# A change to a kernel

A Trainium2 kernel in Tile for eight cores. Each change is traced through the code before it is run; then its result is given, and at the end why.

## The inputs

From the reference program:

~~~python
D_MODEL = 1024
BATCH = 1
SEQ = 256
DEPTH = 2
N_BRANCH = 4
BRANCH_WIDTH = 256
SGU_HEADS = 4
SGU_HEAD_DIM = BRANCH_WIDTH // SGU_HEADS
SGU_CHUNK = 128
CONV_WIDTH = 3
POOL_WINDOWS = (2, 4, 8, 16)
POOL_GROUPS = len(POOL_WINDOWS)
POOL_GROUP_DIM = BRANCH_WIDTH // POOL_GROUPS
GLA_HEADS = 4
GLA_DK = 32
GLA_DV = BRANCH_WIDTH // GLA_HEADS
GLA_RANK = 16
GLA_TAU = 16.0
GLA_CHUNK = 64
D_FF = 2816
N_EXPERTS = 8
TOP_K = 2
EPS = 1e-6
A_COLS = 2 * BRANCH_WIDTH
B_COLS = 3 * BRANCH_WIDTH
C_COLS = BRANCH_WIDTH
D_COLS = 2 * GLA_HEADS * GLA_DK + 2 * GLA_HEADS * GLA_DV + GLA_RANK
G_COLS = N_BRANCH * D_MODEL
IN_COLS = A_COLS + B_COLS + C_COLS + D_COLS + G_COLS
SPLITS = (A_COLS, A_COLS + B_COLS, A_COLS + B_COLS + C_COLS, A_COLS + B_COLS + C_COLS + D_COLS)
N_DENSE = (DEPTH + 1) // 2
N_MOE = DEPTH // 2
kernel_name = "hybrid_gated_multimixer_moe_trunk"
~~~

The reference program's inputs, by name, type and shape, before any split over the cores:

~~~text
x: bfloat16 [1, 256, 1024]
norm_mix: bfloat16 [2, 1024]
w_in: bfloat16 [2, 1024, 6416]
b_gate: bfloat16 [2, 4, 1024]
sgu_w: bfloat16 [2, 4, 128, 128]
sgu_b: bfloat16 [2, 4, 128]
sgu_norm: bfloat16 [2, 256]
conv_w: bfloat16 [2, 3, 256]
conv_b: bfloat16 [2, 256]
pool_w: bfloat16 [2, 4, 64, 64]
pool_scale: bfloat16 [2, 256]
gla_wg2: bfloat16 [2, 16, 128]
gla_bg: bfloat16 [2, 128]
gla_norm: bfloat16 [2, 64]
branch_proj: bfloat16 [2, 4, 256, 1024]
w_out: bfloat16 [2, 1024, 1024]
norm_ffn: bfloat16 [2, 1024]
ffn_w1: bfloat16 [1, 1024, 2816]
ffn_w3: bfloat16 [1, 1024, 2816]
ffn_w2: bfloat16 [1, 2816, 1024]
moe_router: bfloat16 [1, 1024, 8]
moe_w1: bfloat16 [1, 8, 1024, 2816]
moe_w3: bfloat16 [1, 8, 1024, 2816]
moe_w2: bfloat16 [1, 8, 2816, 1024]
final_norm: bfloat16 [1024]
~~~

## The kernel

This version passes the check below. Parts that the changes do not touch are left out, as marked.

~~~python
import ml_dtypes
import numpy as np
import concourse.bass as bass
from concourse import mybir
BF = mybir.dt.bfloat16
HF = mybir.dt.float16
F32 = mybir.dt.float32
ACT = mybir.ActivationFunctionType
OP = mybir.AluOpType
AX = mybir.AxisListType
GROUPS = [list(range(8))]
EPS = 1e-6
SH = ("core_a", "core_b", "hbm")
S, D, F = 256, 1024, 2816
FL = F // 8
CAP = 128
A0, B0, C0, D0, G0 = 0, 512, 1280, 1536, 2320
ET = mybir.EngineType
I32 = mybir.dt.int32
def input_shard_spec():
    return {
        "norm_ffn": (None, SH),
# ... lines 23 to 40 left out
    ident = (p == f).astype(np.float32)
    ones = np.ones((128, 128), np.float32)
    upper = (p <= f).astype(np.float32)
    iota = np.broadcast_to(np.arange(256)[None, :], (128, 256))
# ... lines 45 to 56 left out
def kernel(tc, ins, outs):
    nc = tc.nc
    with tc.manual_schedule(engines={ET.SP, ET.PE, ET.Activation, ET.DVE, ET.Pool}):
        _kernel(tc, nc, ins, outs[0])
def _kernel(tc, nc, ins, out):
# ... lines 62 to 64 left out
    sp, act, pe, dve, pool_e = nc.sync, nc.scalar, nc.tensor, nc.vector, nc.gpsimd
    def dep(a, b, sync=False):
        cls = mybir.DependencyClass.Sync if sync else mybir.DependencyClass.NoSync
        tc.add_manual_dep(a.ins, b.ins.name, mybir.DependencyInfo(cls, mybir.DependencyReason.DATA), reason="order")
    def flip(q):
        return q + 1 - (q % 2) * 2
    import contextlib
    with contextlib.ExitStack() as st:
        cpool = st.enter_context(tc.sbuf_pool(name="cpool", bufs=1))
        wpool = st.enter_context(tc.sbuf_pool(name="wpool", bufs=1))
        apool = st.enter_context(tc.sbuf_pool(name="apool", bufs=1))
        tpool = st.enter_context(tc.sbuf_pool(name="tpool", bufs=1))
        tf = st.enter_context(tc.sbuf_pool(name="tf", bufs=12))
        tb = st.enter_context(tc.sbuf_pool(name="tb", bufs=7))
        psum = st.enter_context(tc.psum_pool(name="psum", bufs=8))
        def ps(name, dtype=F32):
            return psum.tile([128, 512 if dtype == F32 else 1024], dtype, name=name, tag="ps")
        def tft(name):
            return tf.tile([128, S], F32, name=name, tag="tf")
        stream = []
        LEAD = 1.8
        def wdma(out_, in_, us, gate=True):
            d = sp.dma_start(out=out_, in_=in_)
            if gate:
                t, j = 0.0, len(stream) - 1
                while j >= 0 and t < LEAD:
                    t += stream[j][1]
                    j -= 1
                if j >= 0:
                    dep(d, stream[j][0], sync=True)
            stream.append((d, us))
            return d
        def load_branch_w(l):
            w = ins["w_in"][l].rearrange("(k p) n -> p k n", p=128)
            wb = wpool.tile([128, 8, 448], BF, name=f"wb{l}", tag="wb")
            pool_e.memset(wb[:, :, 144:160], 0.0)
            def ld(a, z, src, n=None):
                wdma(wb[:, :, a:z], w[:, :, src if n is None else bass.ds(src, n)], 0.73 if z - a > 32 else 0.45, l > 0)
# ... lines 103 to 117 left out
        def load_gate_w(l):
            w = ins["w_in"][l].rearrange("(k p) n -> p k n", p=128)
            wg = wpool.tile([128, 4, 8, 128], BF, name=f"wg{l}", tag="wg")
            for i in range(4):
                for j in range(2):
                    load_small(1)
                    wdma(
                        wg[:, i, 4 * j : 4 * j + 4], w[:, 4 * j : 4 * j + 4, bass.ds(pid_s * 128 + (G0 + i * D), 128)], 0.73
                    )
            return wg
        def load_proj_w(l):
            wp = wpool.tile([128, 8, 128], BF, name=f"wp{l}", tag="wp")
            for i in range(4):
                wdma(wp[32 * i : 32 * i + 32], ins["branch_proj"][l, i].rearrange("(r c) n -> c r n", c=32), 0.36)
            return wp
        def load_out_w(l):
            t = wpool.tile([128, 8, 128], BF, name=f"wo{l}", tag="wo")
            v_ = ins["w_out"][l].rearrange("(k p) n -> p k n", p=128)
            return t, [(t[:, 4 * j : 4 * j + 4], v_[:, 4 * j : 4 * j + 4], 0.73) for j in range(2)]
        x_tok = apool.tile([128, 2, D], BF, name="x_tok", tag="big1")
        const = cpool.tile([128, const_np.shape[1]], HF, name="const")
# ... lines 139 to 143 left out
        ident = const[:, 0:128]
        ones = const[:, 128:256]
        upper = const[:, 256:384]
        onup = const[:, 128:384].rearrange("p (a t) -> p a t", a=2)
        iota = const[:, 384:640]
        rep4 = const[:, 640:768]
        mh = cpool.tile([128, 2], F32, name="mh")
        dve.memset(mh[:], -0.5)
        warm = cpool.tile([128, 1], F32, name="warm")
        dve.memset(warm[:], 0.0)
        zer = cpool.tile([128, S], F32, name="zer")
        dve.memset(zer[:], 0.0)
        rown = cpool.tile([8, 128], BF, name="rown")
        act.dma_start(out=rown[:], in_=ins["norm_mix"][0].rearrange("(k p) -> k p", p=128))
        rowa = cpool.tile([10, 128], BF, name="rowa")
        rowb = cpool.tile([12, 128], BF, name="rowb")
        rowc = cpool.tile([5, 128], BF, name="rowc")
        wb, wg, wp, wo = [None, None], [None, None], [None, None], [None, None]
        wg2 = cpool.tile([16, 2, 32], BF, name="wg2")
        band = cpool.tile([128, 2, 256], HF, name="band")
        sgw = cpool.tile([128, 2, 128], BF, name="sgw")
        sgb = cpool.tile([1, 2, 128], BF, name="sgb")
        sgn = cpool.tile([128, 2, 32], BF, name="sgn")
        pw = cpool.tile([64, 2, 32], BF, name="pw")
        rt = cpool.tile([128, 8], BF, name="rt")
        oh8 = cpool.tile([128, 8], HF, name="oh8")
        x_own = apool.tile([128, 2, 128], BF, name="x_own")
        wg2r = cpool.tile([16, 2, 4, 32], BF, name="wg2r")
        cx = cpool.tile([128, S + 2], HF, name="cx")
        cs = cpool.tile([128, 2], F32, name="cs")
        halfc = cpool.tile([128, 2, 32], BF, name="halfc")
        ident32 = cpool.tile([128, 128], F32, name="ident32")
        ones32 = cpool.tile([128, 128], F32, name="ones32")
# ... lines 177 to 211 left out
        def load_small(n):
            with nc.allow_non_contiguous_dma(reason="small parameter loads"):
                for _ in range(min(n, len(small))):
                    o_, i_ = small.pop(0)
                    sp.dma_start(out=o_, in_=i_)
# ... lines 217 to 220 left out
        zdum = zer[:].bitcast(HF)
        def keep_warm(n):
            p = ps("pdum")
            for _ in range(n):
                pe.matmul(p[:, 0:512], zdum[:, 0:128], zdum[:, 0:512], start=True, stop=True)
        act.activation(warm[:], warm[:], ACT.Softplus)
        keep_warm(8)
        identb = cpool.tile([128, 128], BF, name="identb")
# ... lines 229 to 231 left out
        g0f = cpool.tile([128, 8], F32, name="g0f")
        dve.tensor_copy(g0f[:], pta[:, 0:8])
        ss0 = cpool.tile([128, 2], F32, name="ss0")
        junk = apool.tile([128, D], BF, name="junk", tag="junk")
        act.activation(junk[:], x_tok[:, 0], ACT.Square, accum_out=ss0[:, 0:1])
        act.activation(junk[:], x_tok[:, 1], ACT.Square, accum_out=ss0[:, 1:2])
        hT = apool.tile([128, 8, S], HF, name="hT0", tag="xa")
# ... lines 239 to 249 left out
        def make_r(name, ss):
            r = tpool.tile([128, 6], F32, name=f"r_{name}", tag="r4")
            dve.tensor_scalar(r[:, 0:2], ss, 1.0 / D, EPS, OP.mult, OP.add)
            pool_e.tensor_tensor(r[:, 0:2], r[:, 0:2], mh[:], OP.pow)
            dve.tensor_scalar(r[:, 4:6], ss, EPS / D, EPS * EPS, OP.mult, OP.add)
            dg = None
            if name != "f0":
                dg = tft(f"dg_{name}")
                dve.tensor_scalar(dg[:, 0:128], ident32[:], r[:, 0:1], None, OP.mult)
                act.activation(dg[:, 128:256], ident32[:], ACT.Copy, scale=r[:, 1:2])
            dve.tensor_tensor(r[:, 2:4], r[:, 0:2], r[:, 0:2], OP.mult)
            return r, dg
        def make_prb(name, dg):
            p = ps(f"prb_{name}")
            pe.matmul(p[:, 0:S], ones32[:], dg[:], start=True, stop=True)
            return p
        def make_rb(name, p):
            rb = tpool.tile([128, S], F32, name=f"rb_{name}", tag="rb")
            act.copy(rb[:], p[:, 0:S])
            return rb
        class Group:
            def __init__(self, *outs):
                self.outs = outs
                self.block = tc.collective(replica_groups=GROUPS, shared_outs=[o[:] for o in outs], sems=len(outs))
                self.cc = self.block.__enter__()
            def send(self, i, src, pat):
                if pat.startswith("all"):
                    return self.cc.remote_dma_broadcast_einops(
                        self.outs[i][:].rearrange("p r f -> p (r f)"),
                        src[:].rearrange("p r f -> p (r f)"),
                        remote_sem=self.cc.sems[i],
                        rearrange="R p (S f) -> S p (R f)",
                    )
                return self.cc.remote_dma_broadcast_einops(self.outs[i][:], src, remote_sem=self.cc.sems[i], repeat=pat)
            def wait(self, i, inc):
                self.cc.wait_inc(self.cc.sems[i], inc, acquire=[self.outs[i][:]])
                return self.outs[i]
            def allgather(self, i, src):
                return self.wait(i, self.send(i, src, "R p f -> S p R f"))
            def alltoall(self, i, src):
                return self.wait(i, self.send(i, src, "all"))
            def close(self):
                self.block.__exit__(None, None, None)
        def dest(name, tag, f=S, dtype=HF):
            return apool.tile([128, 8, f], dtype, name=name, tag=tag)
        def dest_s(name, w_=1):
            return apool.tile([128, 8, 2, w_], F32, name=f"ssa_{name}", tag=f"ssa{w_}")
        spin = cpool.tile([128, 1], F32, name="spin")
        def norm_exchange(name, gcol, grp, base, route=False, sums_first=False, warmers=8):
            xg = tb.tile([128, S], HF, name=f"xg_{name}", tag="tb")
            dve.tensor_scalar(xg[:], xres[:], pf[:, gcol : gcol + 1], None, OP.mult)
            sq = tb.tile([128, S], BF, name=f"sq_{name}", tag="tb")
# ... lines 302 to 305 left out
            if route:
# ... lines 307 to 311 left out
                xg = tpool.tile([128, 2, 128], HF, name="xtk")
# ... lines 313 to 316 left out
            ss1 = tpool.tile([128, 2, w_], F32, name=f"ss1_{name}", tag="ss1")
            sums = dve.tensor_copy(ss1[:], p1v)
            pat = "R p n f -> S p n R f" if route else "R p f -> S p R f"
            def send_x():
                return grp.send(base, xg[:], pat)
            def send_s():
                return grp.send(base + 1, ss1[:], "R p n f -> S p R n f")
            if route or sums_first:
                i1 = send_s()
                i0 = send_x()
                ssa = grp.wait(base + 1, i1)
                pool_e.memset(spin[:], 0.0)
                xa = grp.wait(base, i0)
            else:
                i0 = send_x()
                i1 = send_s()
                xa = grp.wait(base, i0)
                pool_e.memset(spin[:], 0.0)
                ssa = grp.wait(base + 1, i1)
            grp.close()
            ss = tpool.tile([128, 2, w_], F32, name=f"ss_{name}", tag="ss")
# ... lines 338 to 341 left out
        scT = cpool.tile([128, 2, S], HF, name="scT")
        sgwT, cdiag = [None, None], [None, None]
        C_G2, C_GG = 2.0 * 0.7978845608028654 * 0.044715, 1.0 / 0.044715
        def prep_bias():
            ptb = ps("ptb", BF)
            pe.transpose(ptb[:, 0:10], rowa[:], identb[0:10, 0:10])
            hbs = cpool.tile([128, 10], F32, name="hbs")
            dve.tensor_scalar(hbs[:, 0:2], ptb[:, 0:2], -1.0, None, OP.mult)
            dve.tensor_scalar(hbs[:, 2:10], ptb[:, 2:10], 0.5, None, OP.mult)
            return hbs
        pf = cpool.tile([128, 17], F32, name="pf")
        def prep_branch():
# ... lines 354 to 358 left out
            cd = cpool.tile([128, 6, 32], BF, name="cdiag")
# ... lines 360 to 365 left out
            t = cpool.tile([128, 2, 128], BF, name="sgwT")
# ... lines 367 to 375 left out
        def prep_gains():
            ptb = ps("ptd", BF)
            pe.transpose(ptb[:, 0:5], rowc[:], identb[0:5, 0:5])
            dve.tensor_copy(pf[:, 12:17], ptb[:, 0:5])
        hbs = xres = None
        def mixer(l, hT, r, dg, grp):
            nonlocal hbs, xres
            b, g = wb[l], wg[l]
            def tgroup(name, lhs, m):
                p = ps(name)
                for k in range(8):
                    pe.matmul(p[0:m, 0:S], lhs(k), hT[:, k], start=(k == 0), stop=(k == 7))
                return p
            y = apool.tile([128, S], HF, name=f"y{l}", tag="y")
            sg = apool.tile([128, 4, S], HF, name=f"sg{l}", tag="sg")
# ... lines 391 to 397 left out
            kq = tb.tile([128, S], HF, name=f"kq{l}", tag="tb")
# ... lines 399 to 403 left out
            glr = tpool.tile([16, S], HF, name=f"glr{l}", tag="glr")
# ... lines 405 to 415 left out
            def pv_mm(n):
                for k in range(8):
                    pe.matmul(
                        pvv[:, n], hT[:, k, n * 128 : n * 128 + 128], b[:, k, 256:448], start=(k == 0), stop=(k == 7)
                    )
# ... lines 421 to 437 left out
            vz = tpool.tile([128, 2, 128], HF, name=f"vz{l}", tag="vz")
# ... lines 439 to 441 left out
            vq = tpool.tile([128, 2, 64], F32, name=f"vq{l}", tag="vq")
# ... lines 443 to 447 left out
            gv = tpool.tile([128, 2, 64], HF, name=f"gv{l}", tag="gv")
# ... lines 449 to 459 left out
            v2 = tpool.tile([128, 2, 64], F32, name=f"v2{l}", tag="v2")
            dve.scalar_tensor_tensor(v2[:], vq[:], 1.0, v, OP.add, OP.mult)
            nv = tpool.tile([128, 2], F32, name=f"nv{l}", tag="nv")
            nrm = tpool.tile([128, 2], F32, name=f"nrm{l}", tag="nrm")
            jk = tpool.tile([128, 64], F32, name=f"jk{l}", tag="jk")
            uq = tft(f"uq{l}")
            def gate_mm(i):
                return tgroup(f"pgate{l}_{i}", lambda k: g[:, i, k], 128)
            def gate_part(i, p, ks):
                for k in ks:
                    pe.matmul(p[:, 0:S], g[:, i, k], hT[:, k], start=(k == 0), stop=(k == 7))
            def gate_ev(i, p):
                gs = tft(f"gs{l}_{i}")
                dve.tensor_tensor(gs[:], p[:, 0:S], rb[:], OP.mult)
                c = 2 + 4 * l + i
                act.activation(sg[:, i], gs[:], ACT.Tanh, scale=0.5, bias=hbs[:, c : c + 1])
            pg0 = gate_mm(0)
            pcs = []
            for n in range(4):
                pc = ps(f"pc{l}_{n}")
                pcs.append(pc)
                for s_ in range(n // 2 + 1):
                    m_ = 64 if n % 2 == 0 and s_ == n // 2 else 128
                    pe.matmul(
# ... lines 484 to 486 left out
                        start=True,
                        stop=True,
                        tile_position=(32 * n, 0),
                    )
            dve.tensor_tensor(scT[0:64, 0, 0:64], pcs[0][0:64, 0:64], upper[0:64, 0:64], OP.mult)
            dve.tensor_tensor(scT[:, 0, 64:128], pcs[1][:, 0:64], upper[:, 64:128], OP.mult)
            act.copy(scT[:, 0, 128:192], pcs[2][:, 0:64])
            for n in range(2):
# ... lines 495 to 498 left out
            )
            dve.tensor_tensor(scT[0:64, 1, 128:192], pcs[2][0:64, 64:128], upper[0:64, 0:64], OP.mult)
            dve.tensor_scalar(nv[:], nv[:], 1.0 / 256, EPS, OP.mult, OP.add)
            pool_e.tensor_tensor(nv[:], nv[:], mh[:], OP.pow)
            th = tft(f"th{l}")
            act.activation(th[:], p1s[:], ACT.Tanh, scale=0.5)
            pg1 = ps(f"pgate{l}_1")
            gate_part(1, pg1, range(4))
            pm = ps(f"pm{l}")
            for n in range(2):
                pe.matmul(pm[0:32, n * 128 : n * 128 + 128], ones[0:1, 0:32], sgb[:, l], start=(n == 0), stop=False)
            po = ps(f"po{l}")
            pe.matmul(po[:, 0:64], scT[:, 0, 0:128], gv[:, 0], start=True, stop=True)
            pe.matmul(po[:, 64:128], scT[:, 0, 128:256], gv[:, 0], start=True, stop=False)
            pe.matmul(po[:, 64:128], scT[:, 1, 128:256], gv[:, 1], start=False, stop=True)
            for n in range(2):
                act.activation(jk[:], po[:, n * 64 : n * 64 + 64], ACT.Square, accum_out=nrm[:, n : n + 1])
            dve.scalar_tensor_tensor(uq[0:32], uq[0:32], C_GG, p1s[0:32], OP.add, OP.mult)
            dve.scalar_tensor_tensor(nrm[:], nrm[:], 1.0 / 64, r[:, 4:6], OP.mult, OP.add)
            pool_e.tensor_tensor(nrm[:], nrm[:], mh[:], OP.pow)
            act.activation(th[0:32], uq[0:32], ACT.Tanh, scale=C_G2 / 2)
            pcv = ps(f"pcv{l}")
            for i in range(3):
# ... lines 522 to 528 left out
            pl = tpool.tile([64, S], HF, name=f"pl{l}", tag="pl")
            act.copy(pl[:], pp[0:64, 0:S])
            vn = tpool.tile([128, 2, 32], HF, name=f"vn{l}", tag="vn")
            for n in range(2):
                dve.scalar_tensor_tensor(vn[:, n], v2[:, n, 0:32], nv[:, n : n + 1], sgn[:, l], OP.mult, OP.mult)
            dve.scalar_tensor_tensor(y[32:64], pcv[32:64, 0:S], pf[32:64, l : l + 1], p1s[64:96], OP.add, OP.mult)
            for n in range(2):
                pe.matmul(pm[0:32, n * 128 : n * 128 + 128], vn[:, n], sgwT[l], start=False, stop=(n == 1))
            ur = tft(f"ur{l}")
            dve.scalar_tensor_tensor(ur[:], th[:], 1.0, p1s[:], OP.add, OP.mult)
            on = tpool.tile([128, 2, 32], HF, name=f"on{l}", tag="on")
            for n in range(2):
                act.activation(on[:, n], po[:, n * 64 : n * 64 + 32], ACT.Copy, scale=nrm[:, n : n + 1])
            gate_part(1, pg1, range(6, 7))
            pp2 = ps(f"pp2{l}")
            pe.matmul(pp2[64:96, 0:S], pw[:, l], pl[:], start=True, stop=True, tile_position=(0, 64))
            gate_part(1, pg1, range(7, 8))
            pg2 = ps(f"pgate{l}_2")
            gate_part(2, pg2, range(2))
            po2 = ps(f"po2{l}")
            for n in range(2):
                pe.matmul(po2[96:128, n * 128 : n * 128 + 128], on[:, n], ident, start=True, stop=True, tile_position=(0, 96))
            act.activation(y[64:96], pp2[64:96, 0:S], ACT.Copy, scale=pf[64:96, 8 + l : 9 + l])
            dve.tensor_scalar(ur[96:128], ur[96:128], pf[96:128, 10 + l : 11 + l], 0.5, OP.mult, OP.mult)
            dve.scalar_tensor_tensor(y[0:32], pm[0:32, 0:S], UFAC, ur[0:32], OP.mult, OP.mult)
# ... lines 554 to 559 left out
            for i in range(2, 4):
                dve.tensor_scalar(sg[:, i], sg[:, i], 1.0, None, OP.add)
            if l:
                mload(4, done)
            ya = grp.allgather(0, y[:])
            pj = [ps(f"pproj{l}_{i}") for i in range(4)]
            for rr in range(8):
                for i in range(4):
                    pe.matmul(
                        pj[i][:, 0:S],
                        wp[l][32 * i : 32 * i + 32, rr],
                        ya[32 * i : 32 * i + 32, rr],
                        start=(rr == 0),
                        stop=(rr == 7),
                        tile_position=(32 * i, 0),
                    )
            mm = [tb.tile([128, S], HF, name=f"m{l}_{i}", tag="tb") for i in range(4)]
            for i in range(2, 4):
                act.copy(mm[i][:], pj[i][:, 0:S])
            for i in range(2):
                dve.scalar_tensor_tensor(mm[i][:], sg[:, i], 1.0, pj[i][:, 0:S], OP.add, OP.mult)
            for i in range(2, 4):
                dve.tensor_tensor(mm[i][:], mm[i][:], sg[:, i], OP.mult)
            dve.tensor_tensor(mm[0][:], mm[0][:], mm[1][:], OP.add)
            dve.tensor_tensor(mm[2][:], mm[2][:], mm[3][:], OP.add)
            mg = tb.tile([128, S], HF, name=f"mg{l}", tag="tb")
            done = dve.tensor_tensor(mg[:], mm[0][:], mm[2][:], OP.add)
            if l:
                mload(3, done)
            if l == 0:
                xres = apool.tile([128, S], F32, name="xres")
                pt = ps("ptx", BF)
                for n in range(2):
                    pe.transpose(pt[:, n * 128 : n * 128 + 128], x_own[:, n], identb[:])
                act.copy(xres[:], pt[:, 0:256])
                prep_gains()
            keep_warm(8)
            pd = ps("pdum")
            for _ in range(10):
                pe.matmul(pd[:, 0:S], zdum[:, 0:128], mg[:], start=True, stop=True)
            ma = grp.allgather(1, mg[:])
            pw_ = ps(f"pwo{l}")
            for rr in range(8):
                pe.matmul(pw_[:, 0:S], wo[l][:, rr], ma[:, rr], start=(rr == 0), stop=(rr == 7))
            dve.scalar_tensor_tensor(xres[:], pw_[:, 0:S], 0.5, xres[:], OP.mult, OP.add)
        UFAC = 0.5
        w1 = wpool.tile([128, 8, FL], BF, name="w1", tag="fw1")
        w3 = wpool.tile([128, 8, FL], BF, name="w3", tag="fw3")
# ... lines 608 to 614 left out
        w2r = wpool.tile([128, 3, D], BF, name="w2r", tag="fw2")
# ... lines 616 to 618 left out
        def fload(n):
            for _ in range(min(n, len(fq))):
                wdma(*fq.pop(0))
        mw1 = wpool.tile([128, 8, F], BF, name="mw1")
        mw3 = wpool.tile([128, 8, F], BF, name="mw3")
# ... lines 624 to 634 left out
        def mload(n, after=None):
            for _ in range(min(n, len(mlist))):
                d = wdma(*mlist.pop(0))
                if after is not None:
                    dep(d, after, sync=True)
                    after = None
        r0, dg0 = make_r("x", ss0[:])
        pool_e.memset(scT[:], 0.0)
        with nc.allow_non_contiguous_dma(reason="small parameter loads"):
            gq.dma_start(out=rowc[0:2], in_=ins["norm_mix"][:, bass.ds(pid_g * 128, 128)])
            gq.dma_start(out=rowc[2:4], in_=ins["norm_ffn"][:, :])
            gq.dma_start(out=rowc[4:5], in_=ins["final_norm"].rearrange("(o p) -> o p", o=1))
            gq.dma_start(out=rt[:], in_=ins["moe_router"][0][bass.ds(pid_g * 128, 128)])
            gq.dma_start(out=oh8[:], in_=const_d[bass.ds(pid_g, 1), 0:8].rearrange("l c -> (l c)").partition_broadcast(128))
        wo[0], wol = load_out_w(0)
        for t in wol:
            wdma(*t)
        fload(100)
        wb[1] = load_branch_w(1)
        grp = Group(dest("ya0", "ya"), dest("ma0", "ma"), dest("xa_f0", "big1"), dest_s("f0"))
        mixer(0, hT, r0, dg0, grp)
        xa, _, r, dg = norm_exchange("f0", 14, grp, 2, warmers=5)
        grp = Group(dest("fin", "ya"), dest("xa_m1", "xa"), dest_s("m1"))
        rh = tpool.tile([128, 4], F32, name="rh")
        dve.tensor_scalar(rh[:], r[:, 0:4], 0.5, None, OP.mult)
        def ffn_mm(n, w):
            p = ps("pff")
            for k in range(8):
                pe.matmul(p[:, 0:FL], xa[:, k, n * 128 : n * 128 + 128], w[:, k], start=(k == 0), stop=(k == 7))
            return p
        fth = apool.tile([128, 2, FL], F32, name="fth", tag="ma")
        fav = apool.tile([128, 2, FL], HF, name="fav", tag="junk")
        favt = apool.tile([128, 2, 3, 128], HF, name="favt", tag="sg")
        def ffn_u(n, pa):
            th = fth[:, n]
            act.activation(th, pa[:, 0:FL], ACT.Tanh, scale=rh[:, n : n + 1])
            dve.scalar_tensor_tensor(th, th, 1.0, pa[:, 0:FL], OP.add, OP.mult)
            return th
        def ffn_v(n, u, pb_):
            av = fav[:, n]
            dve.scalar_tensor_tensor(av, u, rh[:, 2 + n : 3 + n], pb_[:, 0:FL], OP.mult, OP.mult)
            return av
        def ffn_t(n, av):
            p = ps(f"pav{n}", HF)
            for i, m in pieces:
                pe.transpose(p[0:m, i * 128 : i * 128 + 128], av[:, i * 128 : i * 128 + m], ident)
            t = favt[:, n]
            dve.tensor_copy(t[:, 0:2], p[:, 0:256].rearrange("p (i t) -> p i t", i=2))
            act.copy(t[0:96, 2], p[0:96, 256:384])
            return t
        def ffn_out(n, t, ds_):
            for d in ds_:
                for i, m in pieces:
                    a = (d % 2) * 256 + n * 128
                    pe.matmul(
                        pfs[d // 2][:, a : a + 128],
                        w2r[0:m, i, d * 128 : d * 128 + 128],
                        t[0:m, i],
                        start=(n == 0 and i == 0 and d % 2 == 0),
                        stop=(n == 1 and i == 2 and d % 2 == 1),
                    )
        pa0, pb0 = ffn_mm(0, w1), ffn_mm(0, w3)
        u0 = ffn_u(0, pa0)
        av0 = ffn_v(0, u0, pb0)
        pa1 = ffn_mm(1, w1)
        t0 = ffn_t(0, av0)
        u1 = ffn_u(1, pa1)
        pb1 = ffn_mm(1, w3)
        pfs = [ps(f"pfo{q}") for q in range(4)]
# ... lines 704 to 708 left out
        fpart = apool.tile([128, 8, S], HF, name="fpart", tag="big2")
        for q in range(4):
            for a, z in ((0, 2),) if q < 3 else ((0, 1), (1, 2)):
                o_ = fpart[:, 2 * q + a : 2 * q + z]
                i_ = pfs[q][:, a * 256 : z * 256].rearrange("p (a t) -> p a t", t=256)
                if (q + a) % 2 == 0:
                    act.copy(o_, i_)
                else:
                    dve.tensor_copy(o_, i_)
        wg[1] = load_gate_w(1)
        wp[1] = load_proj_w(1)
        wo[1], wol = load_out_w(1)
        wdma(*wol[0])
        mlist.insert(0, wol[1])
        fin = grp.alltoall(0, fpart)
        act.activation(warm[:], warm[:], ACT.Softplus)
        keep_warm(8)
        po = ps("pffn")
        for rr in range(8):
            pe.matmul(po[:, 0:S], ident, fin[:, rr], start=(rr == 0), stop=(rr == 7))
        dve.tensor_tensor(xres[:], xres[:], po[:, 0:S], OP.add)
        xa, sums, r, dg = norm_exchange("m1", 13, grp, 1, sums_first=True)
        grp = Group(
            dest("ya1", "ya"),
            dest("ma1", "ma"),
            apool.tile([128, 2, 8, 128], HF, name="xta", tag="big1"),
            dest_s("f1", 9),
        )
        mload(13, sums)
        mixer(1, xa, r, dg, grp)
        xta, lgs, sums = norm_exchange("f1", 15, grp, 2, route=True, warmers=0)
        pos_p = ps("ppos")
        banks = [ps(f"pe{i}") for i in range(6)]
        def zero(i):
            pe.matmul(banks[i][:, 0:512], zdum[:, 0:128], zdum[:, 0:512], start=True, stop=True)
        for i in range(6):
            zero(i)
        mload(100, sums)
        mw2 = []
        for i, t in enumerate(("mw2_0", "mw2_1", "fw1", "fw3", "fw2", "wb", "mw2_6", "wg")):
            a, z = (i * 3, min(22, i * 3 + 3)) if t != "mw2_6" else (18, 20)
            if t == "wg":
                a, z = 20, 22
            t = wpool.tile([128, z - a, D], BF, name=f"mw2_{i}", tag=t)
            for q in range(0, z - a, 2):
                n = min(2, z - a - q)
                wdma(t[:, q : q + n], m2v[:, a + q : a + q + n], 0.74 * n)
            mw2 += [t[:, q] for q in range(z - a)]
        rs = tpool.tile([128, 2], F32, name="rs")
        dve.tensor_scalar(rs[:], lgs[:, :, 0], 1.0 / D, EPS, OP.mult, OP.add)
        pool_e.tensor_tensor(rs[:], rs[:], mh[:], OP.pow)
        grp = Group(dest("pr_all", "ya"), dest("pa_all", "ma"), dest_s("fin"))
        lg = lgs[:, :, 1:9]
        lgm = tpool.tile([128, 2, 8], F32, name="lgm")
        dve.tensor_tensor(lgm[:], lg, oh8[:].unsqueeze(1).broadcast_to([128, 2, 8]), OP.mult)
        own = tpool.tile([128, 2], F32, name="own")
        dve.tensor_reduce(own[:], lgm[:], AX.X, OP.add)
        top = tpool.tile([128, 2, 8], F32, name="top")
        wk = tpool.tile([128, 2, 8], F32, name="wk")
        cmb = tpool.tile([128, 2], F32, name="cmb")
        msk = tpool.tile([128, 2], F32, name="msk")
        mskb = tpool.tile([128, 2], HF, name="mskb")
        for n in range(2):
            dve.max(top[:, n], lg[:, n, 0:8])
        dve.tensor_tensor(msk[:], own[:], top[:, :, 1], OP.is_ge)
        dve.tensor_copy(mskb[:], msk[:])
        pe.matmul(pos_p[:, 2:3], ones, mskb[:, 0:1], start=True, stop=False)
        pe.matmul(pos_p[:, 2:3], ones, mskb[:, 1:2], start=False, stop=True)
        pe.matmul(pos_p[:, 0:1], upper, mskb[:, 0:1], start=True, stop=True)
        pe.matmul(pos_p[:, 1:2], ones, mskb[:, 0:1], start=True, stop=False)
        pe.matmul(pos_p[:, 1:2], upper, mskb[:, 1:2], start=False, stop=True)
        pos = tpool.tile([128, 2], F32, name="pos")
        dve.tensor_scalar(pos[:], pos_p[:, 0:2], -1.0, None, OP.add)
        sr = tpool.tile([128, 2, CAP], HF, name="sr")
        sc = tpool.tile([128, 2, CAP], HF, name="sc")
        rm = tpool.tile([128, 2], F32, name="rm")
        dve.tensor_tensor(rm[:], rs[:, 0:2], msk[:], OP.mult)
        def one_hot(out_, p_, w_):
            for n in range(2):
                dve.tensor_scalar(out_[:, n], iota[:, 0:CAP], p_[:, n : n + 1], w_[:, n : n + 1], OP.is_equal, OP.mult)
        one_hot(sr, pos, rm)
        cnt = tpool.tile([128, 2], I32, name="cnt")
        dve.tensor_scalar(cnt[:, 0:1], pos_p[:, 2:3], 1.0, float(CAP), OP.max, OP.min)
        dve.tensor_copy(cnt[:, 1:2], pos_p[:, 2:3])
        ncol = pe.value_load(cnt[0:1, 0:1], min_val=1, max_val=CAP)
        shape = pe.shape_register(0)
        pe.move_shape([shape], [[(1, ncol)]])
        he = apool.tile([128, 8, CAP], BF, name="he", tag="junk")
        xtf = xta[:].rearrange("p n r f -> p n (r f)")
        def gather(sel):
            for k4 in range(4):
                pge = banks[k4][:, 256 : 256 + 2 * CAP]
                for a in range(2):
                    k = k4 * 2 + a
                    for n in range(2):
                        pe.matmul(
                            pge[:, a * CAP : a * CAP + CAP],
                            xtf[:, n, k * 128 : k * 128 + 128],
                            sel[:, n],
                            start=(n == 0),
                            stop=(n == 1),
                        )
                o_ = he[:, k4 * 2 : k4 * 2 + 2]
                i_ = pge.rearrange("p (a c) -> p a c", a=2)
                if k4 % 2 == 0:
                    dve.tensor_copy(o_, i_)
                else:
                    act.copy(o_, i_)
        gather(sr)
        dve.tensor_tensor(wk[:, :, 0], own[:], top[:, :, 0], OP.subtract)
        dve.tensor_tensor(wk[:, :, 1], top[:, :, 1], top[:, :, 0], OP.subtract)
        for n in range(2):
            dve.tensor_scalar(wk[:, n, 0:2], wk[:, n, 0:2], rs[:, n : n + 1], None, OP.mult)
        act.activation(wk[:, :, 2:4], wk[:, :, 0:2], ACT.Exp)
        dve.tensor_scalar(wk[:, :, 4], wk[:, :, 3], 1.0, None, OP.add)
        dve.reciprocal(wk[:, :, 4], wk[:, :, 4])
        dve.tensor_tensor(cmb[:], wk[:, :, 2], wk[:, :, 4], OP.mult)
        dve.tensor_tensor(cmb[:], cmb[:], msk[:], OP.mult)
        cT = tpool.tile([CAP, S], HF, name="cT")
        def combine_matrix():
            pct = ps("pct", HF)
            for n in range(2):
                pe.transpose(pct[0:CAP, n * 128 : n * 128 + 128], sc[:, n], ident)
            dve.tensor_scalar(cT[:], pct[0:CAP, 0:S], 0.5, None, OP.mult)
        ae0 = apool.tile([128, 16, CAP], HF, name="ae0", tag="hT")
        ae1 = apool.tile([128, 6, CAP], HF, name="ae1")
        ae = [ae0[:, i] if i < 16 else ae1[:, i - 16] for i in range(22)]
        ye = apool.tile([CAP, D], HF, name="ye", tag="sg")
        part = apool.tile([128, 8, S], HF, name="part", tag="big2")
        def hidden(w1_, w3_, ae_, pa, pb_, counted):
            for p, w in ((pa, w1_), (pb_, w3_)):
                for k in range(8):
                    o_, i_ = p[:, 0:CAP], he[:, k]
                    if counted:
                        o_, i_ = o_.shape_from_register(shape), i_.shape_from_register(shape)
                    pe.matmul(o_, w(k), i_, start=(k == 0), stop=(k == 7))
            sl = tpool.tile([128, CAP], F32, name="esl", tag=f"esl{hidden.turn % 2}")
            hidden.turn += 1
            act.activation(sl[:], pa[:, 0:CAP], ACT.Tanh, scale=0.5)
            dve.scalar_tensor_tensor(sl[:], sl[:], 1.0, pa[:, 0:CAP], OP.add, OP.mult)
            dve.tensor_tensor(ae_, sl[:], pb_[:, 0:CAP], OP.mult)
        hidden.turn = 0
        def up(py, js):
            for i, j in js:
                pe.matmul(py[j][0:CAP, 0:512], ae[i], mw2[i][:, j * 512 : j * 512 + 512], start=(i == 0), stop=(i == 21))
        def ye_out(py):
            for q in range(4):
                o_, i_ = ye[:, q * 256 : q * 256 + 256], py[q // 2][0:CAP, q % 2 * 256 : q % 2 * 256 + 256]
                if q % 2 == 0:
                    dve.tensor_copy(o_, i_)
                else:
                    act.copy(o_, i_)
        def scatter(more):
            for m2 in range(4):
                pq = ps(f"psc{m2}")
                for a in range(2):
                    m = m2 * 2 + a
                    pe.matmul(pq[:, a * 256 : a * 256 + 256], ye[:, m * 128 : m * 128 + 128], cT[:], start=True, stop=True)
                o_ = part[:, m2 * 2 : m2 * 2 + 2]
                i_ = pq[:, 0:512].rearrange("p (a t) -> p a t", a=2)
                if more:
                    dve.tensor_tensor(o_, i_, o_, OP.add)
                elif m2 % 2 == 0:
                    dve.tensor_copy(o_, i_)
                else:
                    act.copy(o_, i_)
        for i in range(22):
            cols = slice(i * 128, i * 128 + 128)
            hidden(
                lambda k: mw1[:, k, cols], lambda k: mw3[:, k, cols], ae[i], banks[2 * ((i + 1) % 3)], banks[2 * ((i + 1) % 3) + 1], True
            )
            if i == 3:
                one_hot(sc, pos, cmb)
            if i == 8:
                combine_matrix()
        py = [ps("py0"), ps("py1")]
        up(py, [(i, j) for i in range(22) for j in range(2)])
        ye_out(py)
        scatter(False)
        total = nc.values_load(cnt[0:1, 1:2], min_val=0, max_val=S)
        for q in range(1, -(-S // CAP)):
            with tc.If(total > q * CAP):
                dve.tensor_scalar(pos[:], pos[:], -float(CAP), None, OP.add)
                one_hot(sr, pos, rm)
                one_hot(sc, pos, cmb)
                combine_matrix()
                banks[:] = [ps(f"pge{i}") for i in range(4)]
                gather(sr)
                for t, n0, n1 in ((ae0, 0, 16), (ae1, 16, 22)):
                    with tc.For_i(n0, n1) as i:
                        hidden(
                            lambda k: mw1[:, k, bass.ds(i * 128, 128)],
                            lambda k: mw3[:, k, bass.ds(i * 128, 128)],
                            t[:, bass.ds(i - n0, 1)].rearrange("p o c -> p (o c)"),
                            ps("pe0"),
                            ps("pe1"),
                            False,
                        )
                py = [ps("py0"), ps("py1")]
                up(py, [(i, j) for i in range(22) for j in range(2)])
                ye_out(py)
                scatter(True)
        pr_all = grp.alltoall(0, part)
        keep_warm(8)
        pf_ = ps("pfin")
        for r in range(8):
            pe.matmul(pf_[:, 0:S], ident, pr_all[:, r], start=(r == 0), stop=(r == 7))
        dve.tensor_tensor(xres[:], xres[:], pf_[:, 0:S], OP.add)
        xg = tb.tile([128, S], HF, name="xgf", tag="tb")
        dve.tensor_scalar(xg[:], xres[:], pf[:, 16:17], None, OP.mult)
        sq = tb.tile([128, S], BF, name="sqf", tag="tb")
        act.activation(sq[:], xres[:], ACT.Square)
        pss = ps("pssf")
        for n in range(2):
            pe.matmul(pss[:, n : n + 1], sq[:, n * 128 : n * 128 + 128], ones[:, 0:1], start=True, stop=True)
        ptx = ps("ptf", HF)
        for n in range(2):
            pe.transpose(ptx[:, n * 128 : n * 128 + 128], xg[:, n * 128 : n * 128 + 128], ident)
        pays = tpool.tile([128, 2, 1], F32, name="pays")
        act.copy(pays[:, :, 0], pss[:, 0:2])
        pay = tb.tile([128, S], HF, name="pay", tag="tb")
        dve.tensor_copy(pay[:], ptx[:, 0:256])
        i2 = grp.send(2, pays[:], "R p n f -> S p R n f")
        i1 = grp.send(1, pay[:], "R p f -> S p R f")
        ssa = grp.wait(2, i2)
        ssf = tpool.tile([128, 2], F32, name="ssf")
        dve.tensor_reduce(ssf[:], ssa[:, :, :, 0].rearrange("p r n -> p n r"), AX.X, OP.add)
        rf = tpool.tile([128, 2], F32, name="rf")
        dve.tensor_scalar(rf[:], ssf[:], 1.0 / D, EPS, OP.mult, OP.add)
        pool_e.tensor_tensor(rf[:], rf[:], mh[:], OP.pow)
        pa_all = grp.wait(1, i1)
        grp.close()
        ot = apool.tile([128, 2, 8, 128], BF, name="ot", tag="big1")
        dve.tensor_scalar(ot[:, 0], pa_all[:, :, 0:128], rf[:, 0:1], None, OP.mult)
        act.activation(ot[:, 1, 0:4], pa_all[:, 0:4, 128:256], ACT.Copy, scale=rf[:, 1:2])
        dve.tensor_scalar(ot[:, 1, 4:8], pa_all[:, 4:8, 128:256], rf[:, 1:2], None, OP.mult)
        for n in range(2):
            (sp if n == 0 else act).dma_start(
                out=out[0, n * 128 : n * 128 + 128, :], in_=ot[:, n].rearrange("p r f -> p (r f)")
            )
~~~

## The check

Each version is built for the chip and then run in the instruction-level simulator with its race detector on. The run must end, and the outputs must be finite and agree with the reference within bounds. A version can fail by a data race, a semaphore race, a deadlock, NaN or inf, wrong values, a read of memory that it has not written, or a refusal by the build. The simulator fills memory that was never written with NaN and refuses most reads of bytes that still belong to an earlier tile. Tile gives a tile its slot at its first write; tiles of one tag take their slots in the order in which the code first writes them, while other ready work may be reordered; a deadlock over slots is found when the kernel is built.

## Change 1, to the kernel above

~~~diff
--- before.py
+++ after.py
@@ -750,21 +750,21 @@
             if t == "wg":
                 a, z = 20, 22
             t = wpool.tile([128, z - a, D], BF, name=f"mw2_{i}", tag=t)
-            for q in range(0, z - a, 2):
-                n = min(2, z - a - q)
+            step = 1 if i == 7 else 2
+            for q in range(0, z - a, step):
+                n = min(step, z - a - q)
                 wdma(t[:, q : q + n], m2v[:, a + q : a + q + n], 0.74 * n)
             mw2 += [t[:, q] for q in range(z - a)]
         rs = tpool.tile([128, 2], F32, name="rs")
         dve.tensor_scalar(rs[:], lgs[:, :, 0], 1.0 / D, EPS, OP.mult, OP.add)
         pool_e.tensor_tensor(rs[:], rs[:], mh[:], OP.pow)
-        grp = Group(dest("pr_all", "ya"), dest("pa_all", "ma"), dest_s("fin"))
         lg = lgs[:, :, 1:9]
         lgm = tpool.tile([128, 2, 8], F32, name="lgm")
         dve.tensor_tensor(lgm[:], lg, oh8[:].unsqueeze(1).broadcast_to([128, 2, 8]), OP.mult)
         own = tpool.tile([128, 2], F32, name="own")
         dve.tensor_reduce(own[:], lgm[:], AX.X, OP.add)
         top = tpool.tile([128, 2, 8], F32, name="top")
-        wk = tpool.tile([128, 2, 8], F32, name="wk")
+        wk = tpool.tile([128, 2, 9], F32, name="wk")
         cmb = tpool.tile([128, 2], F32, name="cmb")
         msk = tpool.tile([128, 2], F32, name="msk")
         mskb = tpool.tile([128, 2], HF, name="mskb")
@@ -787,9 +787,8 @@
             for n in range(2):
                 dve.tensor_scalar(out_[:, n], iota[:, 0:CAP], p_[:, n : n + 1], w_[:, n : n + 1], OP.is_equal, OP.mult)
         one_hot(sr, pos, rm)
-        cnt = tpool.tile([128, 2], I32, name="cnt")
+        cnt = tpool.tile([128, 1], I32, name="cnt")
         dve.tensor_scalar(cnt[:, 0:1], pos_p[:, 2:3], 1.0, float(CAP), OP.max, OP.min)
-        dve.tensor_copy(cnt[:, 1:2], pos_p[:, 2:3])
         ncol = pe.value_load(cnt[0:1, 0:1], min_val=1, max_val=CAP)
         shape = pe.shape_register(0)
         pe.move_shape([shape], [[(1, ncol)]])
@@ -815,26 +814,58 @@
                 else:
                     act.copy(o_, i_)
         gather(sr)
-        dve.tensor_tensor(wk[:, :, 0], own[:], top[:, :, 0], OP.subtract)
-        dve.tensor_tensor(wk[:, :, 1], top[:, :, 1], top[:, :, 0], OP.subtract)
-        for n in range(2):
-            dve.tensor_scalar(wk[:, n, 0:2], wk[:, n, 0:2], rs[:, n : n + 1], None, OP.mult)
-        act.activation(wk[:, :, 2:4], wk[:, :, 0:2], ACT.Exp)
-        dve.tensor_scalar(wk[:, :, 4], wk[:, :, 3], 1.0, None, OP.add)
-        dve.reciprocal(wk[:, :, 4], wk[:, :, 4])
-        dve.tensor_tensor(cmb[:], wk[:, :, 2], wk[:, :, 4], OP.mult)
-        dve.tensor_tensor(cmb[:], cmb[:], msk[:], OP.mult)
+        msk8 = tpool.tile([128, 2, 8], F32, name="msk8")
+        mskb8 = tpool.tile([128, 2, 8], HF, name="mskb8")
+        pos8 = tpool.tile([128, 2, 8], F32, name="pos8")
+        most = tpool.tile([128, 1], I32, name="most")
+        sc8 = apool.tile([128, 8, 2, CAP], HF, name="sc8", tag="xa")
+        cT8 = apool.tile([CAP, 8, S], HF, name="cT8", tag="big2")
+        pos8_p = ps("ppos8")
+        p8 = pos8_p[:, 0:24].rearrange("p (n e) -> p n e", n=3)
+        def weights(step):
+            if step == 0:
+                dve.tensor_tensor(wk[:, :, 0:8], lg, top[:, :, 0:1].broadcast_to([128, 2, 8]), OP.subtract)
+                dve.tensor_tensor(wk[:, :, 8:9], top[:, :, 1:2], top[:, :, 0:1], OP.subtract)
+                dve.tensor_tensor(wk[:], wk[:], rs[:].unsqueeze(2).broadcast_to([128, 2, 9]), OP.mult)
+                act.activation(wk[:], wk[:], ACT.Exp)
+                dve.tensor_tensor(msk8[:], lg, top[:, :, 1:2].broadcast_to([128, 2, 8]), OP.is_ge)
+                dve.tensor_copy(mskb8[:], msk8[:])
+            elif step == 1:
+                pe.matmul(p8[:, 0], upper, mskb8[:, 0], start=True, stop=False)
+                pe.matmul(p8[:, 1], ones, mskb8[:, 0], start=False, stop=False)
+                pe.matmul(p8[:, 1], upper, mskb8[:, 1], start=False, stop=False)
+                for n in range(2):
+                    pe.matmul(p8[:, 2], ones, mskb8[:, n], start=False, stop=(n == 1))
+            elif step == 2:
+                dve.tensor_scalar(pos8[:], p8[:, 0:2], -1.0, None, OP.add)
+                dve.tensor_reduce(most[:], p8[:, 2], AX.X, OP.max)
+                dve.tensor_scalar(wk[:, :, 8:9], wk[:, :, 8:9], 1.0, None, OP.add)
+                dve.reciprocal(wk[:, :, 8:9], wk[:, :, 8:9])
+                dve.tensor_tensor(wk[:, :, 0:8], wk[:, :, 0:8], wk[:, :, 8:9].broadcast_to([128, 2, 8]), OP.mult)
+                dve.tensor_tensor(wk[:, :, 0:8], wk[:, :, 0:8], msk8[:], OP.mult)
+                dve.tensor_tensor(lgm[:], wk[:, :, 0:8], oh8[:].unsqueeze(1).broadcast_to([128, 2, 8]), OP.mult)
+                dve.tensor_reduce(cmb[:], lgm[:], AX.X, OP.add)
+            else:
+                for e in range(8):
+                    for n in range(2):
+                        dve.tensor_scalar(
+                            sc8[:, e, n],
+                            iota[:, 0:CAP],
+                            pos8[:, n, e : e + 1],
+                            wk[:, n, e : e + 1],
+                            OP.is_equal,
+                            OP.mult,
+                        )
         cT = tpool.tile([CAP, S], HF, name="cT")
-        def combine_matrix():
+        def combine_matrix(cT_, sc_):
             pct = ps("pct", HF)
             for n in range(2):
-                pe.transpose(pct[0:CAP, n * 128 : n * 128 + 128], sc[:, n], ident)
-            dve.tensor_scalar(cT[:], pct[0:CAP, 0:S], 0.5, None, OP.mult)
+                pe.transpose(pct[0:CAP, n * 128 : n * 128 + 128], sc_[:, n], ident)
+            act.activation(cT_, pct[0:CAP, 0:S], ACT.Copy, scale=0.5)
         ae0 = apool.tile([128, 16, CAP], HF, name="ae0", tag="hT")
         ae1 = apool.tile([128, 6, CAP], HF, name="ae1")
         ae = [ae0[:, i] if i < 16 else ae1[:, i - 16] for i in range(22)]
-        ye = apool.tile([CAP, D], HF, name="ye", tag="sg")
-        part = apool.tile([128, 8, S], HF, name="part", tag="big2")
+        ye = apool.tile([CAP, 8, 128], HF, name="ye", tag="sg")
         def hidden(w1_, w3_, ae_, pa, pb_, counted):
             for p, w in ((pa, w1_), (pb_, w3_)):
                 for k in range(8):
@@ -853,22 +884,20 @@
                 pe.matmul(py[j][0:CAP, 0:512], ae[i], mw2[i][:, j * 512 : j * 512 + 512], start=(i == 0), stop=(i == 21))
         def ye_out(py):
             for q in range(4):
-                o_, i_ = ye[:, q * 256 : q * 256 + 256], py[q // 2][0:CAP, q % 2 * 256 : q % 2 * 256 + 256]
+                o_ = ye[:, 2 * q : 2 * q + 2]
+                i_ = py[q // 2][0:CAP, q % 2 * 256 : q % 2 * 256 + 256].rearrange("p (r f) -> p r f", r=2)
                 if q % 2 == 0:
                     dve.tensor_copy(o_, i_)
                 else:
                     act.copy(o_, i_)
-        def scatter(more):
+        def scatter(part):
             for m2 in range(4):
                 pq = ps(f"psc{m2}")
                 for a in range(2):
-                    m = m2 * 2 + a
-                    pe.matmul(pq[:, a * 256 : a * 256 + 256], ye[:, m * 128 : m * 128 + 128], cT[:], start=True, stop=True)
+                    pe.matmul(pq[:, a * 256 : a * 256 + 256], ye[:, m2 * 2 + a], cT[:], start=True, stop=True)
                 o_ = part[:, m2 * 2 : m2 * 2 + 2]
                 i_ = pq[:, 0:512].rearrange("p (a t) -> p a t", a=2)
-                if more:
-                    dve.tensor_tensor(o_, i_, o_, OP.add)
-                elif m2 % 2 == 0:
+                if m2 % 2 == 0:
                     dve.tensor_copy(o_, i_)
                 else:
                     act.copy(o_, i_)
@@ -877,24 +906,24 @@
             hidden(
                 lambda k: mw1[:, k, cols], lambda k: mw3[:, k, cols], ae[i], banks[2 * ((i + 1) % 3)], banks[2 * ((i + 1) % 3) + 1], True
             )
-            if i == 3:
-                one_hot(sc, pos, cmb)
-            if i == 8:
-                combine_matrix()
+            if i in (3, 4, 6, 21):
+                weights({3: 0, 4: 1, 6: 2, 21: 3}[i])
         py = [ps("py0"), ps("py1")]
-        up(py, [(i, j) for i in range(22) for j in range(2)])
-        ye_out(py)
-        scatter(False)
-        total = nc.values_load(cnt[0:1, 1:2], min_val=0, max_val=S)
+        for i in range(22):
+            up(py, [(i, j) for j in range(2)])
+            if 8 <= i < 16:
+                combine_matrix(cT8[:, i - 8], sc8[:, i - 8])
+        total = nc.values_load(most[0:1, 0:1], min_val=0, max_val=S)
         for q in range(1, -(-S // CAP)):
             with tc.If(total > q * CAP):
                 dve.tensor_scalar(pos[:], pos[:], -float(CAP), None, OP.add)
                 one_hot(sr, pos, rm)
                 one_hot(sc, pos, cmb)
-                combine_matrix()
+                combine_matrix(cT[:], sc)
                 banks[:] = [ps(f"pge{i}") for i in range(4)]
                 gather(sr)
-                for t, n0, n1 in ((ae0, 0, 16), (ae1, 16, 22)):
+                aeb = apool.tile([128, 16, CAP], HF, name=f"aeb{q}", tag="hT")
+                for t, n0, n1 in ((aeb, 0, 16), (ae1, 16, 22)):
                     with tc.For_i(n0, n1) as i:
                         hidden(
                             lambda k: mw1[:, k, bass.ds(i * 128, 128)],
@@ -904,15 +933,31 @@
                             ps("pe1"),
                             False,
                         )
-                py = [ps("py0"), ps("py1")]
-                up(py, [(i, j) for i in range(22) for j in range(2)])
-                ye_out(py)
-                scatter(True)
-        pr_all = grp.alltoall(0, part)
-        keep_warm(8)
+                ae[0:16] = [aeb[:, i] for i in range(16)]
+                pyb = [ps("pyb0"), ps("pyb1")]
+                up(pyb, [(i, j) for i in range(22) for j in range(2)])
+                ye_out(pyb)
+                part = apool.tile([128, 8, S], HF, name=f"part{q}", tag="xa")
+                scatter(part)
+                grp = Group(dest(f"pm_all{q}", "hT"))
+                pm_all = grp.alltoall(0, part)
+                grp.close()
+                pf_ = ps("pmore")
+                for e in range(8):
+                    pe.matmul(pf_[:, 0:S], ident, pm_all[:, e], start=(e == 0), stop=(e == 7))
+                dve.tensor_tensor(xres[:], xres[:], pf_[:, 0:S], OP.add)
+        grp = Group(
+            apool.tile([CAP, 8, 128], HF, name="pr_all", tag="ya"),
+            dest("pa0", "ma", 128),
+            dest("pa1", "xa", 128),
+            dest_s("fin"),
+        )
+        ye_out(py)
+        pr_all = grp.alltoall(0, ye)
+        keep_warm(4)
         pf_ = ps("pfin")
-        for r in range(8):
-            pe.matmul(pf_[:, 0:S], ident, pr_all[:, r], start=(r == 0), stop=(r == 7))
+        for e in range(8):
+            pe.matmul(pf_[:, 0:S], pr_all[:, e], cT8[:, e], start=(e == 0), stop=(e == 7))
         dve.tensor_tensor(xres[:], xres[:], pf_[:, 0:S], OP.add)
         xg = tb.tile([128, S], HF, name="xgf", tag="tb")
         dve.tensor_scalar(xg[:], xres[:], pf[:, 16:17], None, OP.mult)
@@ -926,22 +971,25 @@
             pe.transpose(ptx[:, n * 128 : n * 128 + 128], xg[:, n * 128 : n * 128 + 128], ident)
         pays = tpool.tile([128, 2, 1], F32, name="pays")
         act.copy(pays[:, :, 0], pss[:, 0:2])
-        pay = tb.tile([128, S], HF, name="pay", tag="tb")
-        dve.tensor_copy(pay[:], ptx[:, 0:256])
-        i2 = grp.send(2, pays[:], "R p n f -> S p R n f")
-        i1 = grp.send(1, pay[:], "R p f -> S p R f")
-        ssa = grp.wait(2, i2)
+        pay = tb.tile([128, 2, 128], HF, name="pay", tag="tb")
+        for n in range(2):
+            dve.tensor_copy(pay[:, n], ptx[:, n * 128 : n * 128 + 128])
+        i2 = grp.send(3, pays[:], "R p n f -> S p R n f")
+        ix = [grp.send(1 + n, pay[:, n], "R p f -> S p R f") for n in range(2)]
+        ssa = grp.wait(3, i2)
         ssf = tpool.tile([128, 2], F32, name="ssf")
         dve.tensor_reduce(ssf[:], ssa[:, :, :, 0].rearrange("p r n -> p n r"), AX.X, OP.add)
         rf = tpool.tile([128, 2], F32, name="rf")
         dve.tensor_scalar(rf[:], ssf[:], 1.0 / D, EPS, OP.mult, OP.add)
         pool_e.tensor_tensor(rf[:], rf[:], mh[:], OP.pow)
-        pa_all = grp.wait(1, i1)
+        ot = apool.tile([128, 2, 8, 128], BF, name="ot", tag="big1")
+        for n in range(2):
+            pa = grp.wait(1 + n, ix[n])
+            dve.tensor_scalar(ot[:, n, 0:4], pa[:, 0:4], rf[:, n : n + 1], None, OP.mult)
+            act.activation(ot[:, n, 4:8], pa[:, 4:8], ACT.Copy, scale=rf[:, n : n + 1])
+            if n == 0:
+                pool_e.memset(spin[:], 0.0)
         grp.close()
-        ot = apool.tile([128, 2, 8, 128], BF, name="ot", tag="big1")
-        dve.tensor_scalar(ot[:, 0], pa_all[:, :, 0:128], rf[:, 0:1], None, OP.mult)
-        act.activation(ot[:, 1, 0:4], pa_all[:, 0:4, 128:256], ACT.Copy, scale=rf[:, 1:2])
-        dve.tensor_scalar(ot[:, 1, 4:8], pa_all[:, 4:8, 128:256], rf[:, 1:2], None, OP.mult)
         for n in range(2):
             (sp if n == 0 else act).dma_start(
                 out=out[0, n * 128 : n * 128 + 128, :], in_=ot[:, n].rearrange("p r f -> p (r f)")
~~~

### Trace

1. Hunks in order.
- mw2 load: tile `mw2_7` (tag `wg`, two columns) goes out as two DMAs of one column each.
- The final `Group` moves from before the routing to after the `If`. `wk` grows to [128,2,9], and `cnt` shrinks to one column.
- New tiles: `msk8`, `mskb8`, `pos8`, `most`, `sc8` (tag `xa`), `cT8` (tag `big2`), and PSUM tile `ppos8`. `weights(step)` replaces the `cmb` lines.
- `combine_matrix` takes its operands and evacuates on ACT. `ye` becomes [CAP,8,128], and `part` leaves `big2`.
- The loop calls `weights` at i = 3, 4, 6, 21. Eight `combine_matrix` calls sit in the `up` loop at i = 8..15. `total` comes from `most`.
- `If` body: new `aeb` (`hT`), `pyb`, `part1` (`xa`), a `Group` with `pm_all1` (`hT`), and an add into `xres`.
- After it: a four-output `Group`, alltoall of `ye`, eight matmuls with `cT8`. The tail sends `pay` in halves into `pa0` and `pa1`.

2. mw2 load. For i = 7, a = 20, z = 22: q = 0 and q = 1, n = 1, rows 20 and 21. `mw2 += [t[:, q] for q in range(z - a)]` still adds two entries, and both columns are written. This is sound.

3. Expert weights. `wk[:, :, 0:8]` is lg minus top0, column 8 is top1 minus top0, both times `rs`, then Exp. Step 2 adds 1 to column 8, takes the reciprocal, multiplies, and masks with `msk8`. The old `cmb` was exp((own-top0)rs)·msk/(1+exp((top1-top0)rs)), the same thing for the own expert, recovered through `oh8` and the reduce. `lgm` was last read by the `own` reduction, on the same engine with Tile tracking it. Broadcast shapes: [128,2,1] to [128,2,8], and [128,2,1] to [128,2,9]. All agree.

4. PSUM flags in `ppos8`. Columns 0..7 get `start=True`, which clears the whole bank's bits. `p8[:, 1]` with `ones` then finds bits clear and overwrites; `upper` adds onto it. `p8[:, 2]` overwrites at n = 0 and adds at n = 1. Does a missing `start` on columns 8..23 add onto old data? The Trainium skill's PSUM page says the first-matmul flag clears bits over the whole 2 KiB bank on the written quadrants, and that an unflagged matmul overwrites where the bit is clear. All 128 partitions are written, the columns are disjoint, and the matmuls run in order on PE. The sums are right: position of token block 1 is ones·block0 + upper·block1.

5. `most`: `tensor_reduce(most[:], p8[:, 2], AX.X, OP.max)` takes fp32 PSUM [128,8] to I32 [128,1] in SBUF. One PSUM input is legal for the engine. It is a max of whole numbers up to 256, exact in fp32, so no accumulation precision is lost. Whether the builder objects to an integer output here has no printed line; the kernel already lets DVE write I32 from PSUM for `cnt`, though by another op. The residual doubt is small. Row 0 is written by the reduce before `values_load` reads it.

6. PSUM slots, eight in all. Six `banks` and `pos_p` are live: seven. `ppos8`, first written after hidden i = 4, is at most the eighth. Its last read is in `weights(2)` at i = 6; `pos_p` was last read at `cnt`. So `py0` and `py1` take these two slots. Each `pct` then needs a bank that the hidden loop has finished with: the last users are i = 19 (banks 4,5), i = 20 (0,1), i = 21 (2,3), all before the transposes in program order. `pct` is freed by an ACT copy that follows the hidden activations. No cycle.

7. Do the `If` tiles fit while `py` is kept until `ye_out(py)` afterwards? Six slots remain: `pct` (freed by its copy), four `pge`, then `pe0`/`pe1` in the loop, `pyb0`/`pyb1`, four `psc`, `pmore`. The largest concurrent set is four `pge` plus `pe0`/`pe1`, or two `pyb` plus four `psc`; both make six. Each earlier set is freed by evacuations that do not wait on the later one.

8. Engine order around `weights`. PE at i = 4 waits for `mskb8`, which DVE writes after hidden 3's products; that DVE work waits only on PE work already issued. `weights(3)` follows hidden 21 on DVE, and the first transpose comes at `up` i = 8. Hidden 21's product is read only at `up` i = 21. Everything points forward.

9. Tag `xa`: `hT0`, `xa_m1`, `sc8`, `part1`, `pa1`. `sc8` is 8·2·128·2 = 4096 bytes, equal to `xa_m1`. `xa_m1` is last read in mixer 1. `sc8` is last read by the eighth `combine_matrix` call, before the `If`. `part1` is written after that, and `pa1` belongs to a group entered after the `If`. Tag `big2`: `fpart` ended at the first alltoall, then `cT8` at 4096 bytes. Tag `hT`: `ae0` is last read by `up(py)`, also before the `If`; `aeb` then `pm_all1`, each 4096. No live tile is displaced.

10. `aeb` is first written inside `For_i` and read after it. Trips 0, 1, ..., 15 write columns 0..15; `ae1` takes trips 16..21. `up(pyb)` uses the replaced `ae[0:16]`, so all 22 entries are written before the reads. Is slot allocation inside the loop a fault? The slot's earlier owner is finished before the loop, and the address is fixed, so each trip writes the same tile. How the builder brackets a tile born in a loop is not printed; it stays a moderate risk.

11. The collective inside `If`. Could cores disagree on taking it? `most` comes from `lg` and `top`, themselves from sums exchanged by `send_s` to all cores with slots named by R, so every core holds the same counts where the old `cnt` was per expert. All enter or none. The group is closed inside the body and the outer group opens only afterwards, so the two never nest. Lines for semaphore assignment across a skipped body are not printed; no printed line shows a mismatch.

12. Overflow arithmetic: `pos` minus 128, own `sr` and `sc`, `cT` scaled by 0.5, `scatter(part)`, alltoall, identity sum into `xres`. The first 128 slots arrive separately through `cT8`, since `iota` 0..127 matches only positions below 128. Every token lands once.

13. Main path layout. `ye[:, S]` holds D columns of core S; the "all" pattern places it at slot R of `pr_all` on core S. `pf_` adds pr_all[:, e].T ([128, CAP]) times cT8[:, e] ([CAP, 256]), giving [D slice, tokens] as before. Expert e's order equals R because each core holds the expert of its own number and `oh8` uses `pid_g`. Unused slots: banks were zeroed and hidden writes only `ncol` columns of 0..127, so `ye` rows there are finite, and `cT8` rows are zero.

14. `ye` is also rewritten in the `If`: `ye_out(pyb)`, read by `scatter`, then `ye_out(py)` afterwards; tracked write-after-read. `py` has its own banks, untouched by the body.

15. Tail. `pay[:, n]` is [token, 128], `pa0`/`pa1` are [128,8,128], indices 1 and 2, and sums use index 3 of four semaphores. `ot[:, n, 0:4]` and `ot[:, n, 4:8]` cover all columns, scaled by `rf[:, n]`. Waits are on 3, 1, 2, with a Pool instruction between each pair (`pow`, then `memset`). `ot` in `big1` follows `xta`, last read by `gather`. Both output halves are fully written.

16. SBUF growth is a couple of hundred bytes of small tiles, the large ones going into existing tags; no total can be formed.

17. Weighing: shapes, flags, slots and sums all come out right. The riskiest new access is the branch's collective with `aeb` and `pm_all1` in `hT`; the agreement of `most` on all cores and `up(py)` finishing before it answer it. The forecast is a pass, with a build refusal or hang around the conditional collective as the remaining doubt.

Verdict before the run: it passes the check (chance of passing: 75 in 100).

### Result

The version deadlocked.

~~~text
concourse.bass_interp.DeadlockException: Deadlock detected!
Tile pct_1872 (needed by I-1866, BassTileConditionalBlock from kernel.py::918) is waiting for a slot of tag 'ps' of pool 'psum' (bufs=8); only 2 of that tag's slots are held (by py0_1774, py1_1775), but this control-flow block can't start until as many are free as its body uses.
If the tiles on a line above must be live at the same time, raise bufs= for their tag or give some of them another tag.
Core 0, ins I-2055, InstRemoteDMABroadcastHostgenTriggerAnt from kernel.py::274 deadlocked waiting for instruction I-2040, InstRemoteWaitInc from kernel.py::285 to start in instruction I-2055
Core 0, ins I-2055, InstRemoteDMABroadcastHostgenTriggerAnt from kernel.py::274 deadlocked waiting for instruction I-2037, InstRemoteDMABroadcastHostgenTriggerAnt from kernel.py::274 to start in instruction I-2055
Core 0, ins I-2055, InstRemoteDMABroadcastHostgenTriggerAnt from kernel.py::274 deadlocked waiting for instruction I-2023, InstTensorCopy from kernel.py::901 to start in instruction I-2055
Core 0, ins I-2055, InstRemoteDMABroadcastHostgenTriggerAnt from kernel.py::274 deadlocked waiting for instruction I-1866, BassTileConditionalBlock from kernel.py::918 to start in instruction I-2055
Core 0, ins I-2056, InstRegisterAlu from kernel.py::274 deadlocked waiting for instruction I-2038, InstRegisterAlu from kernel.py::274 to start in instruction I-2056
Core 0, ins I-2056, InstRegisterAlu from kernel.py::274 deadlocked waiting for instruction I-2039, InstRemoteDMABroadcastHostgenTriggerAnt from kernel.py::277 to start in instruction I-2056
Core 0, ins I-2057, InstTensorCopy from kernel.py::890 deadlocked waiting for instruction I-2021, InstMatmult from kernel.py::897 to complete in instruction I-2057
Core 0, ins I-2057, InstTensorCopy from kernel.py::890 deadlocked waiting for instruction I-2022, InstMatmult from concourse/kern
~~~

## Trying a fix

The build stops at I-1866, the conditional block that holds the overflow pass: its first line says pct_1872 needs a slot of `ps`, py0_1774 and py1_1775 hold two, and the block starts only when all slots its body uses are free. Two held of eight leave six, so the body wants more than six. It writes sixteen such tiles: `pct`, four `pge`, `pe0`/`pe1` in two loops, two `pyb`, four `psc`, `pmore`. The change moved `ye_out(py)` behind the `If`, so `py` waits for the block and the block for `py`. I-2055, I-2056 and I-2057 queue behind this; the last line is cut. A repair must empty `py` before the `If`. The body also rewrites `ye`, so it needs its own tile; tag `ya` is idle there until `pr_all` and adds no space, while `junk` holds `he`, read inside.

~~~diff
--- before.py
+++ after.py
@@ -883,5 +883,5 @@
             for i, j in js:
                 pe.matmul(py[j][0:CAP, 0:512], ae[i], mw2[i][:, j * 512 : j * 512 + 512], start=(i == 0), stop=(i == 21))
-        def ye_out(py):
+        def ye_out(py, ye):
             for q in range(4):
                 o_ = ye[:, 2 * q : 2 * q + 2]
@@ -891,5 +891,5 @@
                 else:
                     act.copy(o_, i_)
-        def scatter(part):
+        def scatter(part, ye):
             for m2 in range(4):
                 pq = ps(f"psc{m2}")
@@ -914,4 +914,5 @@
             if 8 <= i < 16:
                 combine_matrix(cT8[:, i - 8], sc8[:, i - 8])
+        ye_out(py, ye)
         total = nc.values_load(most[0:1, 0:1], min_val=0, max_val=S)
         for q in range(1, -(-S // CAP)):
@@ -937,7 +938,8 @@
                 pyb = [ps("pyb0"), ps("pyb1")]
                 up(pyb, [(i, j) for i in range(22) for j in range(2)])
-                ye_out(pyb)
+                yeb = apool.tile([CAP, 8, 128], HF, name=f"yeb{q}", tag="ya")
+                ye_out(pyb, yeb)
                 part = apool.tile([128, 8, S], HF, name=f"part{q}", tag="xa")
-                scatter(part)
+                scatter(part, yeb)
                 grp = Group(dest(f"pm_all{q}", "hT"))
                 pm_all = grp.alltoall(0, part)
@@ -953,5 +955,4 @@
             dest_s("fin"),
         )
-        ye_out(py)
         pr_all = grp.alltoall(0, ye)
         keep_warm(4)
~~~

No PSUM tile now lives across the conditional, so all eight slots can be free at its start, and `ye` keeps the first 128 slots' results untouched. `yeb` takes 2048 of the 4096 bytes in `ya`, whose earlier tile ended in mixer 1 and whose next, `pr_all`, comes after the block. What remains is what the first fault may have hidden: `aeb` and `pm_all1` sharing `hT` inside one body, and the conditional collective. Chance of passing: 77 in 100.

The patched version passed the check.

The run confirms the cause: with `ye_out(py, ye)` ahead of the `If` and `yeb` in the body, the version passes. The patch cures the fault for the check and keeps the change's aims, giving up only the late evacuation of `py`. "A repair must empty `py`" is too strong: a body needing six slots would also fit. The result does not show whether the branch was taken, and the patched version was not run on a chip.

## Why change 1 failed

A Tile `If` is scheduled as one unit, and by the message it starts only when as many slots of a tag are free as its body uses. A tile that is filled before the block and read only behind it therefore shrinks what the block can get, for the block's whole length. In the earlier passing kernel `ye_out(py)` and `scatter(False)` stood before `total = nc.values_load`, so nothing in `ps` was held at the branch.

On a chip. The build stops while the instructions are being ordered, so no program exists and nothing reaches a chip.

The trace in hindsight. Step 7 met the right place and closed it wrongly: "Six slots remain" and "both make six" compared the free slots with a peak of live tiles counted by hand. It took for granted that the branch may start on that peak while outer tiles stay held. The build asked for more than the six.

The printed code showed the danger: `py` filled before `with tc.If`, its only reader after it, and a body that makes more `ps` tiles than the tag has slots. The earlier kernel drained `py` first.

Step 14 saw `ye` rewritten by both calls and called it a tracked write-after-read. For the data that holds, but the same dependence also ties the release of `py` to the body. Step 17 took the false closing over when it listed "slots" among the things that "all come out right". It kept some doubt about a hang and placed it in the conditional collective, which the patched version keeps unchanged and which passes the check.

To carry over. When a tile is filled before a Tile `If` and still read after it, in PSUM or in SBUF, count the slots of its tag that are left while it is held against what the whole body needs of that tag at entry, not against a hand count of the body's peak of live tiles.
